# A change to a kernel

A Trainium2 kernel in Tile for eight cores. Each change is traced through the code before it is run; then its result is given, and at the end why.

## The inputs

From the reference program:

~~~python
D_MODEL = 1024
BATCH = 1
SEQ = 1024
DEPTH = 1
D_MIX = D_MODEL
D_CONV = D_MIX // 2
CONV_GROUPS = 8
D_GLA = D_MIX - D_CONV
GLA_HEADS = 4
HEAD_V = D_GLA // GLA_HEADS
HEAD_K = HEAD_V // 2
D_GLA_K = GLA_HEADS * HEAD_K
GATE_RANK = 16
GATE_NORMALIZER = 16.0
CHUNK = 64
D_FF = 2816
CONV_WIDTH = 3
EPS = 1e-6
SPLIT_SIZES = (D_CONV, D_CONV, D_CONV,
               D_GLA_K, D_GLA_K, D_GLA, D_GLA,
               GATE_RANK, GATE_RANK)
D_IN = sum(SPLIT_SIZES)
kernel_name = "hybrid_shortconv_gla_convffn_encoder"
_drawn_inputs = setup_float32
def setup_float32(seed: int = 0) -> dict:
    key = jax.random.key(0)
    ks = jax.random.split(key, 20)
    f32 = jnp.float32
    nrm = lambda k, shape, scale: jax.random.normal(k, shape, f32) * scale
    gain = lambda k, shape: 1.0 + 0.05 * jax.random.normal(k, shape, f32)
    return {
        "x": jax.random.normal(ks[0], (BATCH, SEQ, D_MODEL), f32),
        "norm_mix_pre": gain(ks[1], (DEPTH, D_MODEL)),
        "norm_mix_post": gain(ks[2], (DEPTH, D_MODEL)),
        "norm_ffn_pre": gain(ks[3], (DEPTH, D_MODEL)),
        "norm_ffn_post": gain(ks[4], (DEPTH, D_MODEL)),
        "w_in": nrm(ks[5], (DEPTH, D_MODEL, D_IN), D_MODEL ** -0.5),
        "conv_a": nrm(ks[6], (DEPTH, CONV_WIDTH, D_CONV), CONV_WIDTH ** -0.5),
        "gate_up_fwd": nrm(ks[7], (DEPTH, GATE_RANK, D_GLA_K), GATE_RANK ** -0.5),
        "gate_bias_fwd": nrm(ks[8], (DEPTH, D_GLA_K), 0.1),
        "gate_up_bwd": nrm(ks[9], (DEPTH, GATE_RANK, D_GLA_K), GATE_RANK ** -0.5),
        "gate_bias_bwd": nrm(ks[10], (DEPTH, D_GLA_K), 0.1),
        "gla_head_norm": gain(ks[11], (DEPTH, HEAD_V)),
        "w_out": nrm(ks[12], (DEPTH, D_MIX, D_MODEL), D_MIX ** -0.5),
        "w_up": nrm(ks[13], (DEPTH, D_MODEL, 2 * D_FF), D_MODEL ** -0.5),
        "conv_ffn": nrm(ks[14], (DEPTH, CONV_WIDTH, 2 * D_FF), CONV_WIDTH ** -0.5),
        "w_down": nrm(ks[15], (DEPTH, D_FF, D_MODEL), D_FF ** -0.5),
    }
def setup_float32(seed=0):
    import zlib
    import numpy as np
    out = dict(_drawn_inputs(seed))
    spreads = {}
    factors = {'gate_bias_fwd': 4.621, 'gate_bias_bwd': 4.306}
    for name, (base, spread) in spreads.items():
        noise = np.random.default_rng([zlib.crc32(name.encode()), seed]).standard_normal(out[name].shape)
        drawn = base * np.exp(spread * noise) if base else spread * noise
        out[name] = jnp.asarray(drawn.astype(out[name].dtype))
    for name, factor in factors.items():
        out[name] = (out[name] * factor).astype(out[name].dtype)
    return out
def setup_inputs():
    return {k: jnp.asarray(v).astype(jnp.bfloat16) for k, v in setup_float32(0).items()}
~~~

## The kernel

This version passes the check below.

~~~python
import math
import concourse.bass as bass
from concourse import mybir
from concourse.libnrt import (
    TRN2_NUM_CORES_PER_NODE,
    PhysicalAddress,
    get_dma_mask_from_physical,
    logical_to_physical_core_id,
)
from concourse.kernels.custom_comms.operand import DstId, remote_transfer
BF = mybir.dt.bfloat16
F32 = mybir.dt.float32
ACT = mybir.ActivationFunctionType
OP = mybir.AluOpType
ET = mybir.EngineType
P = 128
T = 1024
D = 1024
KT = 8
DFF = 2816
HF = DFF // 2
NF = HF // P
EPS = 1e-6
OWN = 130
OWX = 132
def input_shard_spec():
    return {
        "gate_up_fwd": (None, None, ("core_a", "core_b")),
        "gate_up_bwd": (None, None, ("core_a", "core_b")),
        "gate_bias_fwd": (None, ("core_a", "core_b")),
        "gate_bias_bwd": (None, ("core_a", "core_b")),
    }
class Peers:
    def __init__(self, arm):
        self.r = arm.logical % 8
        self.base = arm.logical - self.r
        self.par = arm.node_id_4 & 1
        self.me = arm.pa.phys
    def phys(self, r):
        return logical_to_physical_core_id(self.base + r, self.par, trn_type="TRN2")
    def mask(self, r):
        return get_dma_mask_from_physical(self.me, self.phys(r))
    def mask_from(self, a, b):
        return get_dma_mask_from_physical(self.phys(a), self.phys(b))
    def send(self, r, mask, sem, src, dst):
        pa = PhysicalAddress.from_phys(self.phys(r))
        return remote_transfer(
            dst_ids=[DstId(rid=pa.rid, pnc=pa.pnc)],
            dma_engine_mask=mask,
            remote_sem=sem.sem,
            src=src,
            dst=dst,
        )
    def spread(self, n=2):
        taken, masks = 0, {}
        order = sorted(range(8), key=lambda d: bin(self.mask(d)).count("1"))
        for d in order:
            free = self.mask(d) & ~taken
            mine = [e for e in range(16) if free >> e & 1][:n]
            assert len(mine) == n
            masks[d] = sum(1 << e for e in mine)
            taken |= masks[d]
        return masks
def kernel(tc, ins, outs):
    nc = tc.nc
    x = ins["x"][0]
    w_in = ins["w_in"][0]
    w_out = ins["w_out"][0]
    w_up = ins["w_up"][0]
    w_down = ins["w_down"][0]
    out = outs[0][0]
    groups = [list(range(8))]
    pid = nc.partition_id()
    head = pid // 2
    u = pid % 2
    import contextlib
    with contextlib.ExitStack() as st:
        st.enter_context(nc.allow_low_precision("bf16 operands"))
        st.enter_context(nc.allow_non_contiguous_dma("weight column slices"))
        const = st.enter_context(tc.sbuf_pool(name="const", bufs=1))
        wts = st.enter_context(tc.sbuf_pool(name="wts", bufs=1))
        act = st.enter_context(tc.sbuf_pool(name="act", bufs=1))
        work = st.enter_context(tc.sbuf_pool(name="work", bufs=2))
        psum = st.enter_context(tc.psum_pool(name="ps", bufs=8))
        def ps(shape, dt=F32):
            return psum.tile(shape, dt, tag="ps", name="ps")
        mst = contextlib.ExitStack()
        mix = mst.enter_context(tc.sbuf_pool(name="mix", bufs=1))
        def after(inst, other):
            tc.add_manual_dep(
                inst.ins, other.ins.name,
                mybir.DependencyInfo(mybir.DependencyClass.Sync, mybir.DependencyReason.DATA),
                reason="bounded prefetch",
            )
        xts = [mix.tile([P, D], BF, tag="xt", bufs=8, name="xt") for _ in range(8)]
        xw = act.tile([P, D], BF, name="xw")
        prowA = const.tile([10, P], BF, name="prowA")
        wr = mix.tile([P, KT, 224], BF, tag="wr", name="wr")
        w_in_k = w_in.rearrange("(k p) c -> p k c", p=P)
        for i in range(8):
            nc.sync.dma_start(out=xts[i][:], in_=x[i * P:(i + 1) * P, :])
            if i == 0:
                nc.sync.dma_start(out=prowA[0:8, :], in_=ins["norm_mix_pre"][0].rearrange("(k p) -> k p", p=P))
            if i == 1:
                nc.sync.dma_start(out=wr[:, :, 0:64], in_=w_in_k[:, :, bass.ds(pid * 64 + 2048, 64)])
                nc.sync.dma_start(out=wr[:, :, 64:96], in_=w_in_k[:, :, 3072:3104])
        nc.sync.dma_start(out=wr[:, :, 160:224], in_=w_in_k[:, :, bass.ds(head * 64 + 1792, 64)])
        nc.sync.dma_start(out=wr[:, :, 96:160], in_=w_in_k[:, :, bass.ds(head * 64 + 1536, 64)])
        nc.sync.dma_start(out=xw[:], in_=x[bass.ds(pid * P, P), :])
        nc.scalar.preload_act_table_set("natural_log_exp_and_others")
        warm = mix.tile([P, D], BF, tag="junk", bufs=1, name="junk")
        nc.vector.memset(warm[:], 0.0)
        wps = ps([P, 512])
        for _ in range(4):
            nc.tensor.matmul(wps[:], warm[:, 0:P], warm[:, 0:512], start=True, stop=True)
        ident = const.tile([P, P], BF, name="ident")
        nc.gpsimd.memset(ident[:], 1.0)
        nc.gpsimd.affine_select(
            out=ident[:], in_=ident[:], pattern=[[1, P]], compare_op=OP.is_equal,
            fill=0.0, base=0, channel_multiplier=-1,
        )
        prow = const.tile([102, P], BF, name="prow")
        gup = const.tile([32, P], BF, name="gup")
        nc.gpsimd.memset(gup[:], 0.0)
        gp = nc.gpsimd
        gp.dma_start(out=prowA[8:9, 0:64], in_=ins["gate_bias_fwd"][0:1, :])
        gp.dma_start(out=prowA[8:9, 64:128], in_=ins["gate_bias_bwd"][0:1, :])
        gp.dma_start(out=gup[0:16, 0:64], in_=ins["gate_up_fwd"][0])
        gp.dma_start(out=gup[16:32, 64:128], in_=ins["gate_up_bwd"][0])
        gp.dma_start(out=prowA[9:10, :], in_=ins["gla_head_norm"][0:1, :])
        w2 = wts.tile([P, KT, 2048], BF, tag="wbig", name="w2")
        cf = ins["conv_ffn"][0]
        rows = [
            (66, 78, ins["conv_a"][0].rearrange("t (k p) -> (t k) p", p=P)),
            (78, 86, ins["norm_mix_post"][0].rearrange("(k p) -> k p", p=P)),
            (86, 94, ins["norm_ffn_pre"][0].rearrange("(k p) -> k p", p=P)),
            (94, 102, ins["norm_ffn_post"][0].rearrange("(k p) -> k p", p=P)),
        ]
        for t in range(3):
            rows.append((11 * t, 11 + 11 * t, cf[t, bass.ds(u * HF, HF)].rearrange("(k p) -> k p", p=P)))
            rows.append((33 + 11 * t, 44 + 11 * t, cf[t, bass.ds(u * HF + DFF, HF)].rearrange("(k p) -> k p", p=P)))
        for c0, s0 in ((1536, 2560), (1792, 2816), (0, 512), (512, 1024), (1024, 0), (256, 768), (768, 1280), (1280, 256)):
            nc.sync.dma_start(out=w2[:, :, c0:c0 + 256], in_=w_in_k[:, :, s0:s0 + 256])
            for a, b, src in rows[:2]:
                nc.sync.dma_start(out=prow[a:b, :], in_=src)
            rows = rows[2:]
        dgp = const.tile([P, KT, P], BF, name="dgp")
        wo = wts.tile([P, KT, D], BF, tag="wmid", name="wo")
        wo_v = w_out.rearrange("(k p) c -> p k c", p=P)
        pieces = []
        for k2 in range(8):
            pieces.append(nc.sync.dma_start(out=wo[:, k2:k2 + 1, :], in_=wo_v[:, k2:k2 + 1, :]))
        wug = wts.tile([P, KT, HF], BF, name="wug")
        wuv = wts.tile([P, KT, HF], BF, name="wuv")
        w_up_k = w_up.rearrange("(k p) c -> p k c", p=P)
        def bounded(inst, n=3):
            after(inst, pieces[-n])
            pieces.append(inst)
        held = []
        for c0 in range(0, HF, 256):
            n = min(256, HF - c0)
            for wt, o0 in ((wug, 0), (wuv, DFF)):
                d_ = nc.sync.dma_start(out=wt[:, :, c0:c0 + n], in_=w_up_k[:, :, bass.ds(u * HF + (o0 + c0), n)])
                bounded(d_)
                if len(pieces) == 9:
                    held.append(d_)
        ones_d = const.tile([P, P], BF, name="ones_d")
        nc.vector.memset(ones_d[:], 1.0 / D)
        ones_e = const.tile([P, P], BF, name="ones_e")
        nc.vector.memset(ones_e[:], 1.0 / P)
        sgn = const.tile([P, 2], F32, name="sgn")
        nc.vector.memset(sgn[0:64, 0:1], 1.0 / 16)
        nc.vector.memset(sgn[64:128, 0:1], -1.0 / 16)
        nc.vector.memset(sgn[0:64, 1:2], -1.0 / 16)
        nc.vector.memset(sgn[64:128, 1:2], 1.0 / 16)
        epsc = const.tile([P, 1], F32, name="epsc")
        nc.vector.memset(epsc[:], EPS)
        mhalf = const.tile([P, 2], F32, name="mhalf")
        nc.vector.memset(mhalf[:], -0.5)
        lnq = const.tile([P, 1], F32, name="lnq")
        nc.vector.memset(lnq[:], math.log(0.125))
        g_pre_t = const.tile([P, 8], F32, name="g_pre_t")
        g_pre = g_pre_t[:]
        pB = const.tile([P, 2], F32, name="pB")
        bias = pB[:, 0:1]
        hnorm = pB[:, 1:2]
        def gpre():
            ptp = ps([P, 8], BF)
            nc.tensor.transpose(ptp[:], prowA[0:8, :], ident[0:8, 0:8])
            nc.vector.tensor_copy(g_pre_t[:], ptp[:])
        def biases():
            ptb = ps([P, 10], BF)
            nc.tensor.transpose(ptb[:], prowA[:], ident[0:10, 0:10])
            nc.vector.tensor_copy(pB[:], ptb[:, 8:10])
        def rsqrt(dst, src, eps, tmp=None):
            t_ = dst if tmp is None else tmp
            nc.scalar.activation(t_, src, ACT.Ln, bias=epsc[:] if eps else 0.0)
            nc.scalar.activation(dst, t_, ACT.Exp, scale=-0.5)
        o_got = act.tile([P, 4, OWN], BF, name="o_got")
        h2 = act.tile([P, KT, OWN], BF, name="h2")
        g_got = act.tile([P, NF, P], BF, name="g_got")
        cst = st.enter_context(contextlib.ExitStack())
        cc = cst.enter_context(
            tc.collective(replica_groups=groups, shared_outs=[o_got[:], h2[:], g_got[:]], sems=3)
        )
        s_o, s_h, s_g = cc.sems
        def arms():
            return tc.SwitchCoreId([ET.Pool], n=TRN2_NUM_CORES_PER_NODE)
        wa = wts.tile([P, KT, 224], BF, name="wa")
        def wv():
            nc.vector.tensor_tensor(
                wa[:, :, 0:96], wr[:, :, 0:96], g_pre.unsqueeze(2).broadcast_to([P, KT, 96]), OP.mult)
        def wqk():
            nc.gpsimd.tensor_tensor(
                wa[:, :, 96:224], wr[:, :, 96:224], g_pre.unsqueeze(2).broadcast_to([P, KT, 128]), OP.mult)
        dup = const.tile([P, 2, 2, 64], BF, name="dup")
        for a in range(2):
            nc.gpsimd.tensor_copy(dup[:, a, :, :], ident[:, 64 * a:64 * a + 64].unsqueeze(1).broadcast_to([P, 2, 64]))
        xT = act.tile([P, KT, T + 4], BF, tag="xT", name="xT")
        nc.vector.memset(xT[:, :, 0:2], 0.0)
        nc.vector.memset(xT[:, :, T + 2:T + 4], 0.0)
        ms = const.tile([P, 9], F32, name="ms")
        rs = const.tile([P, 9], F32, name="rs")
        rs2 = const.tile([P, 8], F32, name="rs2")
        vtok = mix.tile([P, 8, 64], BF, name="vtok")
        lrT = mix.tile([32, T + 1], BF, name="lrT")
        nc.vector.memset(lrT[:, 0:1], 0.0)
        X = mix.tile([P, T], F32, name="X")
        Xc = X[:].rearrange("p (c t) -> p c t", t=P)
        q_in = mix.tile([P, T], BF, name="q_in")
        k_in = mix.tile([P, T], BF, name="k_in")
        ktok = mix.tile([P, 8, P], BF, name="ktok")
        lnx = const.tile([P, 9], F32, name="lnx")
        qk = [None] * 4
        lrps = [None] * 2
        vls = [None] * 8
        grs = [None] * 8
        lrts = [None] * 8
        def stats(i, eng=nc.scalar):
            src = xts[i] if i < 8 else xw
            vec = eng is nc.vector
            junk = mix.tile([P, D], BF, tag="junkv" if vec and i < 8 else "junk", bufs=1, name="junk")
            if vec:
                nc.vector.scalar_tensor_tensor(junk[:], src[:], 1.0 / D, src[:], OP.mult, OP.mult, accum_out=ms[:, i:i + 1])
            else:
                nc.scalar.activation(junk[:], src[:], ACT.Square, scale=1.0 / 32, accum_out=ms[:, i:i + 1])
        def roots(i, n=1):
            rsqrt(rs[:, i:i + n], ms[:, i:i + n], EPS, tmp=lnx[:, i:i + n])
        def rootp(i):
            nc.gpsimd.tensor_scalar(lnx[:, i:i + 2], ms[:, i:i + 2], EPS, 0.0, OP.add, OP.add)
            nc.gpsimd.tensor_tensor(rs[:, i:i + 2], lnx[:, i:i + 2], mhalf[:], OP.pow)
        def root2(i):
            nc.gpsimd.tensor_tensor(rs2[:, i:i + 2], rs[:, i:i + 2], rs[:, i:i + 2], OP.mult)
        def transp(i):
            xt = xts[i]
            tp = ps([P, KT, P], BF)
            for k in range(KT):
                nc.tensor.transpose(tp[:, k, :], xt[:, k * P:(k + 1) * P], ident[:])
            nc.vector.tensor_copy(xT[:, :, 2 + i * P:2 + (i + 1) * P], tp[:])
        def vlm(i):
            if i % 2 == 0:
                vt_ = ps([P, 192 + P])
                vls[i] = vls[i + 1] = vt_[:, 0:192].rearrange("p (a c) -> p a c", a=2)
                grs[i] = grs[i + 1] = vt_[:, 192:192 + P]
            vl = vls[i][:, i % 2, :]
            for k in range(KT):
                nc.tensor.matmul(vl, xT[:, k, 2 + i * P:2 + (i + 1) * P], wa[:, k, 0:96], start=k == 0, stop=k == KT - 1)
        def gram(i):
            for k in range(KT):
                xc = xT[:, k, 2 + i * P:2 + (i + 1) * P]
                nc.tensor.matmul(grs[i], xc, xc, start=k == 0, stop=k == KT - 1)
        def gdiag(i):
            gd = mix.tile([P, P], BF, tag="gd", bufs=2, name="gd")
            nc.vector.scalar_tensor_tensor(gd[:], grs[i], 1.0 / D, ident[:], OP.mult, OP.mult, accum_out=ms[:, i:i + 1])
        def lrt_(i):
            lrt = mix.tile([P, 32], BF, tag="lrt", bufs=3, name="lrt")
            nc.scalar.activation(lrt[:], vls[i][:, i % 2, 64:96], ACT.Copy, scale=rs[:, i:i + 1])
            lrts[i] = lrt
        def vt(i):
            nc.vector.tensor_tensor(
                vtok[:, i:i + 2, :], vls[i][:, :, 0:64], rs2[:, i:i + 2].unsqueeze(2).broadcast_to([P, 2, 64]), OP.mult)
        def lrm(i):
            hf = i // 4
            if i % 4 == 0:
                lrps[hf] = ps([32, 512], BF)
            nc.tensor.transpose(lrps[hf][:, (i % 4) * P:(i % 4 + 1) * P], lrts[i][:], ident[:])
            if i % 4 == 3:
                nc.scalar.copy(lrT[:, 1 + hf * 512:1 + (hf + 1) * 512], lrps[hf][:])
        kqp, kqs = [None] * 2, [None] * 2
        def kqm(hf, k0, k1):
            if k0 == 0:
                kqp[hf] = ps([P, 512])
            for k in range(k0, k1):
                nc.tensor.matmul(
                    kqp[hf][:], wa[:, k, 96:224],
                    xT[:, k, 2 + hf * 512:2 + (hf + 1) * 512], start=k == 0, stop=k == KT - 1)
        def kqc(hf):
            kqs[hf] = mix.tile([P, 512], BF, tag="kqs", bufs=2, name="kqs")
            nc.scalar.copy(kqs[hf][:], kqp[hf][:])
        def kqd(hf):
            for a in (1, 0):
                qk[2 * hf + a] = ps([P, 512])
                nc.tensor.matmul(qk[2 * hf + a][:], dup[:, a, :, :].rearrange("p d f -> p (d f)"), kqs[hf][:], start=True, stop=True)
        pres = [None] * 2
        eqk = [None] * 2
        def prem(hf):
            pre = ps([P, 512])
            nc.tensor.matmul(pre[0:64, :], gup[:, 0:64], lrT[:, 1 + hf * 512:513 + hf * 512], start=True, stop=True)
            nc.tensor.matmul(pre[64:128, :], gup[:, 64:128], lrT[:, hf * 512:512 + hf * 512], start=True, stop=True)
            pres[hf] = pre
        abs_, mns = [None] * 2, [None] * 2
        def gate_abs(hf):
            ab = mix.tile([P, 512], F32, tag="ab", bufs=2, name="ab")
            nc.scalar.activation(ab[:], pres[hf][:], ACT.Abs, bias=bias)
            abs_[hf] = ab
        def gate_ex(hf):
            nc.scalar.activation(abs_[hf][:], abs_[hf][:], ACT.Exp, scale=-1.0)
        def gate_ln(hf):
            nc.scalar.activation(abs_[hf][:], abs_[hf][:], ACT.Ln, bias=1.0)
        def gate_min(hf):
            mn = mix.tile([P, 512], F32, tag="mn", bufs=2, name="mn")
            nc.vector.tensor_scalar(mn[:], pres[hf][:], bias, 0.0, OP.add, OP.min)
            mns[hf] = mn
        def gate_scan(hf):
            sl = slice(hf * 512, (hf + 1) * 512)
            mn = mns[hf]
            nc.vector.tensor_tensor_scan(
                X[:, sl], mn[:], abs_[hf][:], 0.0 if hf == 0 else X[:, 511:512], OP.add, OP.subtract)
        def gate_dd(hf):
            dd = mns[hf][:].rearrange("p (c t) -> p c t", t=P)
            nc.vector.tensor_tensor(
                dd, Xc[:, 4 * hf:4 * hf + 4, :],
                Xc[:, 4 * hf:4 * hf + 4, 64:65].broadcast_to([P, 4, P]), OP.subtract,
            )
        eks, eqs = [None] * 2, [None] * 2
        def gate_ek(hf):
            eks[hf] = mix.tile([P, 512], BF, tag="ee", bufs=4, name="ek")
            nc.scalar.activation(eks[hf][:], mns[hf][:], ACT.Exp, scale=sgn[:, 1:2])
        def gate_eq(hf):
            eqs[hf] = mix.tile([P, 512], BF, tag="ee", bufs=4, name="eq")
            nc.scalar.activation(eqs[hf][:], mns[hf][:], ACT.Exp, scale=sgn[:, 0:1], bias=lnq[:])
        def kscaled(hf):
            sl = slice(hf * 512, (hf + 1) * 512)
            nc.vector.tensor_tensor(k_in[:, sl], qk[2 * hf + 1][:], eks[hf][:], OP.mult)
        def qscaled(hf):
            sl = slice(hf * 512, (hf + 1) * 512)
            nc.vector.tensor_tensor(q_in[:, sl], qk[2 * hf][:], eqs[hf][:], OP.mult)
        def ktm(hf):
            kt = ps([P, 4, P], BF)
            for c in range(4):
                nc.tensor.transpose(kt[:, c, :], k_in[:, (4 * hf + c) * P:(4 * hf + c + 1) * P], ident[:])
            nc.scalar.copy(ktok[:, 4 * hf:4 * hf + 4, :], kt[:])
        am = mix.tile([P, 2, 8, P], BF, tag="wr", name="am")
        scs = {}
        def scm(hf, d):
            sc = ps([P, 4, P])
            for c in range(4):
                cs = slice((4 * hf + c) * P, (4 * hf + c + 1) * P)
                nc.tensor.matmul(sc[:, c, :], k_in[64 * d:64 * d + 64, cs], q_in[64 * d:64 * d + 64, cs], start=True, stop=True)
            scs[hf, d] = sc
        def amc(hf, d):
            dst = am[:, d, 4 * hf:4 * hf + 4, :]
            if d == 0 or hf == 0:
                nc.scalar.copy(dst, scs[hf, d][:])
            else:
                nc.vector.tensor_copy(dst, scs[hf, d][:])
            sg = 1 if d == 0 else -1
            nc.gpsimd.affine_select(
                out=dst, in_=dst, pattern=[[0, 4], [sg, P]], compare_op=OP.is_ge,
                fill=0.0, base=0, channel_multiplier=-sg,
            )
        hO = act.tile([P, KT, OWX], BF, name="hO")
        xo = act.tile([P, KT, OWX], BF, name="xo")
        ms0 = const.tile([P, OWN], F32, name="ms0")
        emr = const.tile([P, OWN], BF, name="emr")
        rown = const.tile([P, OWX], F32, name="rown")
        def own_x():
            nc.gpsimd.tensor_copy(xo[:], xT[:, :, bass.ds(pid * P, OWX)])
            sq = mix.tile([P, KT, OWX], BF, tag="junk", bufs=1, name="junk")
            nc.vector.tensor_tensor(sq[:], xo[:], xo[:], OP.mult)
            nc.gpsimd.tensor_tensor(hO[:], xo[:], g_pre.unsqueeze(2).broadcast_to([P, KT, OWX]), OP.mult)
            return sq
        def own_ms(sq):
            msp = ps([P, OWX])
            for k in range(KT):
                nc.tensor.matmul(msp[:], ones_d[:], sq[:, k, :], start=k == 0, stop=k == KT - 1)
            return msp
        def own_ln(msp):
            nc.scalar.activation(rown[:], msp[:], ACT.Ln, bias=epsc[:])
        def own_exp(msp):
            nc.scalar.activation(rown[:], rown[:], ACT.Exp, scale=-0.5)
        def own_m(msp):
            nc.scalar.activation(ms0[:], msp[:, 1:131], ACT.Identity, bias=epsc[:])
        def own_scale():
            nc.gpsimd.tensor_tensor(hO[:], hO[:], rown[:].unsqueeze(1).broadcast_to([P, KT, OWX]), OP.mult)
        arg = const.tile([P, 2, 8], F32, name="arg")
        fac = const.tile([P, 2, 8], F32, name="fac")
        dec = const.tile([P, 8], F32, name="dec")
        kvs = mix.tile([P, 8, 64], F32, tag="ab", bufs=2, name="ab")
        sp = mix.tile([P, 8, 64], BF, name="sp")
        osb = mix.tile([P, 8, OWN], BF, tag="junkv", bufs=1, name="junk")[0:64, :, :]
        def args():
            nc.gpsimd.tensor_tensor(arg[0:64, 0, 1:8], Xc[0:64, 1:8, 64], Xc[0:64, 0:7, 127], OP.subtract)
            nc.gpsimd.tensor_tensor(arg[64:128, 0, 0:7], Xc[64:128, 0:7, 64], Xc[64:128, 1:8, 0], OP.subtract)
            nc.gpsimd.tensor_tensor(arg[0:64, 1, :], Xc[0:64, :, 127], Xc[0:64, :, 64], OP.subtract)
            nc.gpsimd.tensor_tensor(arg[64:128, 1, ::-1], Xc[64:128, :, 0], Xc[64:128, :, 64], OP.subtract)
        def facs():
            nc.scalar.activation(fac[:], arg[:], ACT.Exp, scale=sgn[:, 0:1])
        def decs():
            nc.gpsimd.tensor_tensor(dec[0:64, :], fac[0:64, 0, :], fac[0:64, 1, :], OP.mult)
            nc.gpsimd.tensor_tensor(dec[64:128, :], fac[64:128, 0, ::-1], fac[64:128, 1, :], OP.mult)
        kvh = []
        def kvm(hf):
            if hf == 0:
                kvh.append(ps([P, 8, 64]))
            kv = kvh[0]
            for c in range(4 * hf, 4 * hf + 4):
                nc.tensor.matmul(kv[0:64, c, :], ktok[:, c, 0:64], vtok[:, c, :], start=True, stop=True)
                nc.tensor.matmul(kv[64:128, 7 - c, :], ktok[:, c, 64:128], vtok[:, c, :], start=True, stop=True)
        def states(fills):
            kv = kvh[0]
            nc.vector.tensor_tensor(kvs[:], kv[:], fac[:, 1, :].unsqueeze(2).broadcast_to([P, 8, 64]), OP.mult)
            for n in range(1, 7):
                nc.vector.scalar_tensor_tensor(kvs[:, n, :], kvs[:, n - 1, :], dec[:, n:n + 1], kvs[:, n, :], OP.mult, OP.add)
                if n < 5:
                    spc(n - 1)
                fills[n]()
            nc.vector.tensor_tensor(
                sp[0:64, 5:8, :], kvs[0:64, 4:7, :], fac[0:64, 0, 5:8].unsqueeze(2).broadcast_to([64, 3, 64]), OP.mult)
            nc.vector.tensor_tensor(
                sp[64:128, 0:3, :], kvs[64:128, 6:3:-1, :], fac[64:128, 0, 0:3].unsqueeze(2).broadcast_to([64, 3, 64]), OP.mult)
        def spc(n):
            nc.scalar.mul(sp[0:64, n + 1, :], kvs[0:64, n, :], fac[0:64, 0, n + 1:n + 2])
            nc.scalar.mul(sp[64:128, 6 - n, :], kvs[64:128, n, :], fac[64:128, 0, 6 - n:7 - n])
        ops_ = [None] * 2
        def om(hf):
            op = ps([64, 4, P])
            for c in range(4):
                cc_ = 4 * hf + c
                nc.tensor.matmul(op[:, c, :], vtok[:, cc_, :], am[:, 0, cc_, :], start=c == 0, stop=False, skip_group_check=True)
                nc.tensor.matmul(op[:, c, :], vtok[:, cc_, :], am[:, 1, cc_, :], start=False, stop=False, skip_group_check=True)
            ops_[hf] = op
        def oi(hf):
            op = ops_[hf]
            for c in range(4):
                cc_ = 4 * hf + c
                cs = slice(cc_ * P, (cc_ + 1) * P)
                nc.tensor.matmul(op[:, c, :], sp[:, cc_, :], q_in[:, cs], start=False, stop=True, skip_group_check=True)
        def oc(hf):
            op = ops_[hf]
            if hf == 0:
                cp = nc.scalar.copy
                cp(osb[0:64, 0:4, 1:129], op[:])
                cp(osb[0:64, 1:5, 0], op[:, :, 127])
                return cp(osb[0:64, 0:3, 129], op[:, 1:4, 0])
            cp = nc.vector.tensor_copy
            cp(osb[0:64, 4:8, 1:129], op[:])
            cp(osb[0:64, 5:8, 0], op[:, 0:3, 127])
            return cp(osb[0:64, 3:7, 129], op[:, :, 0])
        yT = act.tile([P, KT, OWN], BF, name="yT")
        cv = act.tile([P, 4, 3, OWX], BF, name="cv")
        mcv = act.tile([P, 4, OWX], BF, name="mcv")
        dg = act.tile([P, 3, 4, P], BF, name="dg")
        sgo = act.tile([P, 4, OWN], BF, name="sgo")
        pT = const.tile([P, 102], F32, name="pT")
        pgs = [None] * 2
        egs = [None] * 2
        def params():
            ptp2 = ps([P, 102], BF)
            nc.tensor.transpose(ptp2[:], prow[:], ident[0:102, 0:102])
            nc.vector.tensor_copy(pT[:], ptp2[:])
        def convm(j):
            pj = ps([P, 3, OWX])
            for a in range(3):
                c0 = 512 * a + j * P
                for k in range(KT):
                    nc.tensor.matmul(pj[:, a, :], w2[:, k, c0:c0 + P], hO[:, k, :], start=k == 0, stop=k == KT - 1)
            nc.scalar.copy(cv[:, j, :, :], pj[:])
            nc.gpsimd.tensor_tensor(mcv[:, j, :], cv[:, j, 0, :], cv[:, j, 1, :], OP.mult)
        def diag(j, n):
            for t in range(3):
                nc.gpsimd.tensor_tensor(
                    dg[:, t, j:j + n, :], ident[:].unsqueeze(1).broadcast_to([P, n, P]),
                    pT[:, 66 + 4 * t + j:66 + 4 * t + j + n].unsqueeze(2).broadcast_to([P, n, P]), OP.mult)
        def convt(j, n):
            yp = ps([P, n, OWN])
            for jj in range(n):
                for t in range(3):
                    nc.tensor.matmul(yp[:, jj, :], dg[:, t, j + jj, :], mcv[:, j + jj, t:t + OWN], start=t == 0, stop=t == 2)
            nc.vector.tensor_tensor(yT[:, j:j + n, :], yp[:], cv[:, j:j + n, 2, 1:131], OP.mult)
        def gom(j2):
            pg = ps([P, 2, OWN])
            for jj in range(2):
                c0 = 1536 + (2 * j2 + jj) * P
                for k in range(KT):
                    nc.tensor.matmul(pg[:, jj, :], w2[:, k, c0:c0 + P], hO[:, k, 1:131], start=k == 0, stop=k == KT - 1)
            pgs[j2] = pg
        def goa(j2):
            eg = work.tile([P, 2, OWN], F32, tag="eg", bufs=2, name="eg")
            nc.scalar.activation(eg[:], pgs[j2][:], ACT.Abs)
            nc.scalar.activation(eg[:], eg[:], ACT.Exp, scale=-1.0)
            nc.scalar.activation(eg[:], eg[:], ACT.Ln, bias=1.0)
            egs[j2] = eg
        def gob(j2):
            eg, pg = egs[j2], pgs[j2]
            nc.vector.scalar_tensor_tensor(eg[:], pg[:], 0.0, eg[:], OP.min, OP.subtract)
            nc.scalar.activation(eg[:], eg[:], ACT.Exp)
        def goc(j2):
            nc.vector.scalar_tensor_tensor(sgo[:, 2 * j2:2 * j2 + 2, :], egs[j2][:], hnorm, pgs[j2][:], OP.mult, OP.mult)
        def warmup(n):
            wt_ = ps([P, 512])
            for _ in range(n):
                nc.tensor.matmul(wt_[:], ident[:], w2[:, 0, 0:512], start=True, stop=True)
        V, A = nc.vector, nc.scalar
        with tc.manual_schedule(engines={ET.PE, ET.Activation, ET.DVE, ET.Pool}):
            nc.gpsimd.memset(arg[:], 0.0)
            nc.gpsimd.memset(sp[:], 0.0)
            nc.gpsimd.memset(osb[0:64, 0, 0:1], 0.0)
            nc.gpsimd.memset(osb[0:64, 7, OWN - 1:OWN], 0.0)
            transp(0)
            gpre()
            stats(0)
            transp(1)
            stats(1)
            rootp(0)
            root2(0)
            wv()
            transp(2)
            stats(2)
            vlm(0)
            vlm(1)
            lrt_(0)
            lrt_(1)
            transp(3)
            vlm(2)
            lrm(0)
            lrm(1)
            stats(4)
            transp(4)
            vlm(3)
            gram(3)
            gdiag(3)
            stats(6)
            rootp(2)
            root2(2)
            wqk()
            vt(0)
            transp(5)
            vlm(4)
            stats(7)
            lrt_(2)
            lrt_(3)
            transp(6)
            vlm(5)
            gram(5)
            gdiag(5)
            vt(2)
            lrm(2)
            lrm(3)
            roots(4, 2)
            transp(7)
            vlm(6)
            biases()
            prem(0)
            lrt_(4)
            lrt_(5)
            kqm(0, 0, 2)
            roots(6, 2)
            vlm(7)
            root2(4)
            sq = own_x()
            root2(6)
            lrm(4)
            lrm(5)
            gate_abs(0)
            kqm(0, 2, 4)
            lrt_(6)
            lrt_(7)
            gate_ex(0)
            gate_min(0)
            lrm(6)
            lrm(7)
            msp = own_ms(sq)
            gate_ln(0)
            gate_scan(0)
            prem(1)
            gate_abs(1)
            own_ln(msp)
            kqm(0, 4, 8)
            gate_ex(1)
            own_exp(msp)
            own_scale()
            kqm(1, 0, 8)
            gate_ln(1)
            own_m(msp)
            gate_min(1)
            gate_dd(0)
            gate_scan(1)
            kqc(0)
            gate_ek(0)
            kqc(1)
            gate_eq(0)
            kqd(0)
            kqd(1)
            gate_dd(1)
            args()
            gate_ek(1)
            gate_eq(1)
            facs()
            decs()
            nc.gpsimd.tensor_scalar(emr[:], ms0[:], EPS, 0.0, OP.mult, OP.add)
            kscaled(0)
            vt(4)
            kscaled(1)
            qscaled(0)
            vt(6)
            qscaled(1)
            gom(0)
            ktm(0)
            params()
            ktm(1)
            scm(0, 0)
            scm(0, 1)
            diag(0, 2)
            kvm(0)
            kvm(1)
            amc(0, 0)
            amc(0, 1)
            scm(1, 0)
            scm(1, 1)
            gom(1)
            g_post, g_ffn = pT[:, 78:86], pT[:, 86:94]
            ones_x = const.tile([P, KT, P], BF, name="ones_x")
            ones_z = const.tile([P, KT, P], BF, name="ones_z")
            gpf = const.tile([P, KT], F32, name="gpf")
            xog = act.tile([P, KT, OWN], BF, name="xog")
            side = []
            for m in range(KT):
                side.append((ones_x[:, m, :], ones_d[:], g_post[:, m:m + 1], 2.0))
                side.append((ones_z[:, m, :], ones_d[:], g_post[:, m:m + 1], g_post[:, m:m + 1]))
            def fill(n, eng=nc.vector):
                for _ in range(min(n, len(side))):
                    dst, src, a, b = side.pop(0)
                    eng.tensor_scalar(dst, src, a, b, OP.mult, OP.mult)
            def xogp(a, b):
                for m in range(a, b):
                    nc.gpsimd.tensor_scalar(xog[:, m, :], xo[:, m, 1:131], g_ffn[:, m:m + 1], 0.0, OP.mult, OP.add)
            nop = lambda: None
            states({1: lambda: amc(1, 0), 2: lambda: amc(1, 1), 3: nop, 4: nop, 5: nop, 6: nop})
            fill(8)
            nc.gpsimd.tensor_tensor(gpf[:], g_post, g_ffn, OP.mult)
            convm(0)
            om(0)
            om(1)
            goa(0)
            oi(0)
            oi(1)
            oc(0)
            oc_last = oc(1)
            after(held[0], oc_last)
            diag(2, 2)
            for arm in arms():
                pe = Peers(arm)
                masks = pe.spread()
                hh, uu = pe.r // 2, pe.r % 2
                cc.remote_dma_fused([
                    pe.send(d, masks[d], s_o, osb[0:64, d, :], o_got[64 * uu:64 * uu + 64, hh, :]) for d in range(8)
                ])
            goa(1)
            gob(0)
            gob(1)
            convm(1)
            goc(0)
            goc(1)
            xogp(0, 4)
            convm(2)
            convt(0, 2)
            convm(3)
            zps = [ps([P, 3, OWN]) for _ in range(3)]
            grp = ((0, 3), (3, 3), (6, 2))
            def zm(g, ks):
                g0, gn = grp[g]
                for m in range(gn):
                    for k in ks:
                        nc.tensor.matmul(
                            zps[g][:, m, :], wo[:, k, (g0 + m) * P:(g0 + m + 1) * P], yT[:, k, :],
                            start=m == 0 and k == 0, stop=k == KT - 1, skip_group_check=True)
            cc.wait_inc(s_o, 16, acquire=[o_got[:]])
            osq = act.tile([P, 4, OWN], BF, name="osq")
            og = act.tile([P, 4, OWN], BF, name="og")
            rh = act.tile([P, 4, OWN], BF, name="rh")
            osq_i = nc.vector.tensor_tensor(osq[:], o_got[:], o_got[:], OP.mult)
            pms = []
            for j2 in range(2):
                pm = ps([P, 2, OWN])
                for jj in range(2):
                    nc.tensor.matmul(pm[:, jj, :], ones_e[:], osq[:, 2 * j2 + jj, :], start=True, stop=False)
                    nc.tensor.matmul(pm[:, jj, :], ones_e[:], emr[:], start=False, stop=True)
                pms.append(pm)
            nc.vector.tensor_tensor(og[:], o_got[:], sgo[:], OP.mult)
            for j2 in range(2):
                lt = work.tile([P, 2, OWN], F32, tag="eg", bufs=2, name="eg")
                rsqrt(rh[:, 2 * j2:2 * j2 + 2, :], pms[j2][:], 0.0, tmp=lt[:])
            for g in range(3):
                zm(g, (0, 1))
            convt(2, 1)
            convt(3, 1)
            for k in (2, 3):
                for g in range(3):
                    zm(g, (k,))
            for j2 in range(2):
                nc.vector.tensor_tensor(
                    yT[:, 4 + 2 * j2:6 + 2 * j2, :], og[:, 2 * j2:2 * j2 + 2, :], rh[:, 2 * j2:2 * j2 + 2, :], OP.mult)
            xogp(4, KT)
            fill(8)
        mst.close()
        ffn = st.enter_context(tc.sbuf_pool(name="ffn", bufs=1, reuse_waits="tile"))
        zg = ffn.tile([P, KT, OWN], BF, name="zg")
        zf = ffn.tile([P, KT, OWN], BF, name="zf")
        zq = ffn.tile([P, KT, OWN], BF, name="zq")
        zb = ffn.tile([P, KT, OWN], BF, name="zb")
        xz = ffn.tile([P, NF * P], BF, tag="gb", name="gb")[:, 0:KT * OWN].rearrange("p (k t) -> p k t", k=KT)
        with tc.manual_schedule(engines={ET.PE, ET.Activation, ET.DVE, ET.Pool}):
            s1, s2, s3 = ps([P, OWN]), ps([P, OWN]), ps([P, OWN])
            sums = {1: (s1, zq, lambda m: ones_d[:]), 2: (s2, xz, lambda m: ones_x[:, m, :]), 3: (s3, zq, lambda m: ones_z[:, m, :])}
            def sm(a, g):
                dst, src, w_ = sums[a]
                g0, gn = grp[g]
                for m in range(g0, g0 + gn):
                    nc.tensor.matmul(dst[:], w_(m), src[:, m, :], start=m == 0, stop=m == KT - 1)
            for g, (g0, gn) in enumerate(grp):
                zm(g, (4, 5, 6, 7))
                gs = slice(g0, g0 + gn)
                if g == 2:
                    nc.scalar.activation(zq[:, gs, :], zps[g][:, 0:gn, :], ACT.Square)
                nc.scalar.copy(zb[:, gs, :], zps[g][:, 0:gn, :])
                if g < 2:
                    nc.vector.tensor_tensor(zq[:, gs, :], zb[:, gs, :], zb[:, gs, :], OP.mult)
                nc.vector.tensor_tensor(xz[:, gs, :], zb[:, gs, :], xo[:, gs, 1:131], OP.mult)
                nc.gpsimd.tensor_tensor(zf[:, gs, :], zb[:, gs, :], gpf[:, gs].unsqueeze(2).broadcast_to([P, gn, OWN]), OP.mult)
            for a, g in ((1, 0), (3, 0), (2, 0), (1, 1), (3, 1), (1, 2), (3, 2), (2, 1), (2, 2)):
                sm(a, g)
            dz = const.tile([P, OWN], F32, name="dz")
            dzb = const.tile([P, OWN], BF, name="dzb")
            lnz = const.tile([P, OWN], F32, name="lnz")
            rzb = const.tile([P, OWN], BF, name="rzb")
            s0 = const.tile([P, OWN], F32, name="s0")
            nc.scalar.activation(lnz[:], s1[:], ACT.Ln, bias=epsc[:])
            nc.scalar.activation(dz[:], lnz[:], ACT.Exp, scale=0.5)
            nc.scalar.activation(dzb[:], lnz[:], ACT.Exp, scale=0.5)
            nc.vector.scalar_tensor_tensor(s0[:], s1[:], EPS, ms0[:], OP.add, OP.mult)
            nc.vector.tensor_tensor(s0[:], s0[:], s3[:], OP.add)
            s4 = const.tile([P, OWN], F32, name="s4")
            xs = ffn.tile([P, NF * P], BF, tag="ga", name="ga")[:, 0:KT * OWN].rearrange("p (k t) -> p k t", k=KT)
            def zstep(eng, a, b, add):
                if add:
                    eng.tensor_tensor(zf[:, a:b, :], zf[:, a:b, :], xs[:, a:b, :], OP.add)
                else:
                    eng.tensor_tensor(xs[:, a:b, :], xog[:, a:b, :], dzb[:].unsqueeze(1).broadcast_to([P, b - a, OWN]), OP.mult)
            zstep(nc.gpsimd, 0, 2, False)
            zstep(nc.gpsimd, 0, 2, True)
            nc.vector.tensor_tensor(s4[:], s2[:], dz[:], OP.mult)
            zstep(nc.vector, 2, 5, False)
            nc.vector.tensor_tensor(s0[:], s0[:], s4[:], OP.add)
            rx = const.tile([P, OWN], BF, name="rx")
            lnr = const.tile([P, OWN], F32, name="lnr")
            rsqrt(rx[:], s0[:], 0.0, tmp=lnr[:])
            nc.scalar.activation(rzb[:], lnz[:], ACT.Exp, scale=-0.5)
            warmup(6)
            zstep(nc.vector, 5, 8, False)
            zstep(nc.vector, 2, 5, True)
            zstep(nc.vector, 5, 8, True)
            h2o = ffn.tile([P, KT, OWN], BF, name="h2o")
            for a in range(2):
                ks = slice(4 * a, 4 * a + 4)
                h2_last = nc.vector.tensor_tensor(h2o[:, ks, :], zf[:, ks, :], rx[:].unsqueeze(1).broadcast_to([P, 4, OWN]), OP.mult)
            for g0, gn in grp:
                zp = zps[g0 // 3]
                for m in range(gn):
                    zg_last = nc.scalar.mul(zg[:, g0 + m, :], zb[:, g0 + m, :], g_post[:, g0 + m:g0 + m + 1])
            nc.scalar.preload_act_table_set("silu_and_others")
            nc.gpsimd.tensor_tensor(
                dgp[:], ident[:].unsqueeze(1).broadcast_to([P, KT, P]),
                pT[:, 94:102].unsqueeze(2).broadcast_to([P, KT, P]), OP.mult)
        x2 = ffn.tile([P, KT, P], BF, name="x2")
        x2t = ffn.tile([P, D], BF, name="x2t")
        all_a = ffn.tile([P, 4, D], BF, name="all_a")
        all_b = ffn.tile([P, 4, D], BF, name="all_b")
        for arm in arms():
            pe = Peers(arm)
            cc.remote_dma_fused([pe.send(pe.r ^ 1, pe.mask(pe.r ^ 1), s_h, h2o[:], h2[:])])
        cc.wait_inc(s_h, 16, acquire=[h2[:]])
        wda = wts.tile([P, 16, D], BF, tag="wbig", name="wda")
        wdb = wts.tile([P, 6, D], BF, tag="wmid", name="wdb")
        def wd(k):
            return wda[:, k, :] if k < 16 else wdb[:, k - 16, :]
        for k in range(2 * NF):
            first = u * HF + k * P if k < NF else HF - u * HF + (k - NF) * P
            d_ = nc.sync.dma_start(out=wd(k), in_=w_down[bass.ds(first, P), :])
            bounded(d_, 4)
            if k == 0:
                after(d_, zg_last)
        g_own = ffn.tile([P, NF * P], BF, tag="ga", name="ga")[:].rearrange("p (k t) -> p k t", k=NF)
        g_oth = ffn.tile([P, NF * P], BF, tag="gb", name="gb")[:].rearrange("p (k t) -> p k t", k=NF)
        ups = {}
        def up_own(i, half):
            wt = (wug, wuv)[half]
            up = ps([P, 2, OWN])
            for k in range(KT):
                nc.tensor.matmul(up[:, 0, :], wt[:, k, i * P:(i + 1) * P], h2o[:, k, :], start=k == 0, stop=k == KT - 1, skip_group_check=True)
            ups[i, half] = up
        def up_peer(i, half):
            wt = (wug, wuv)[half]
            up = ups[i, half]
            for k in range(KT):
                nc.tensor.matmul(up[:, 1, :], wt[:, k, i * P:(i + 1) * P], h2[:, k, :], start=k == 0, stop=k == KT - 1, skip_group_check=True)
        for i in range(3):
            for half in range(2):
                up_own(i, half)
        for t_, e_ in ((all_a, nc.vector), (all_b, nc.gpsimd)):
            after(e_.memset(t_[:].rearrange("p a b -> p (a b)").bitcast(F32), 0.0), h2_last)
        nc.vector.tensor_tensor(x2[:], zg[:, :, 1:129], rzb[:, 1:129].unsqueeze(1).broadcast_to([P, KT, P]), OP.mult)
        xp = ps([P, D], BF)
        for m in range(KT):
            nc.tensor.transpose(xp[:, m * P:(m + 1) * P], x2[:, m, :], ident[:])
        nc.vector.tensor_tensor(x2t[:], xp[:], xw[:], OP.add)
        for i in range(NF):
            us = []
            for half in range(2):
                if i >= 3:
                    up_own(i, half)
                up_peer(i, half)
                up = ups[i, half]
                b0 = 33 * half + i
                w = [pT[:, b0 + 11 * t:b0 + 11 * t + 1] for t in range(3)]
                cu = ffn.tile([P, 2, P], F32, tag="cu%d" % half, bufs=2, name="cu")
                nc.scalar.activation(cu[:], up[:, :, 1:129], ACT.Copy, scale=w[1])
                if half == 1 and i < 8:
                    cw = ffn.tile([P, 2, P], BF, tag="cw", bufs=2, name="cw")
                    nc.scalar.activation(cw[:], up[:, :, 0:128], ACT.Copy, scale=w[0])
                else:
                    cw = None
                    nc.vector.scalar_tensor_tensor(cu[:], up[:, :, 0:128], w[0], cu[:], OP.mult, OP.add)
                nc.vector.scalar_tensor_tensor(cu[:], up[:, :, 2:130], w[2], cu[:], OP.mult, OP.add)
                us.append(cu)
            if cw is not None:
                nc.gpsimd.tensor_tensor(us[1][:], us[1][:], cw[:], OP.add)
            sg_ = ffn.tile([P, 2, P], F32, tag="sg", bufs=2, name="sg")
            silu_last = nc.scalar.activation(sg_[:], us[0][:], ACT.Silu)
            pool_ = nc.vector if i == NF - 1 else nc.gpsimd
            g_last = pool_.tensor_tensor(g_oth[:, i, :], sg_[:, 1, :], us[1][:, 1, :], OP.mult)
            pool_.tensor_tensor(g_own[:, i, :], sg_[:, 0, :], us[1][:, 0, :], OP.mult)
            if i in (3, 7, 10):
                a = {3: 0, 7: 4, 10: 8}[i]
                for arm in arms():
                    pe = Peers(arm)
                    cc.remote_dma_fused([
                        pe.send(pe.r ^ 1, pe.mask(pe.r ^ 1), s_g, g_oth[:, a:i + 1, :], g_got[:, a:i + 1, :])
                    ])
        cc.wait_inc(s_g, 48, acquire=[g_got[:]])
        cst.close()
        cc = cst.enter_context(tc.collective(replica_groups=groups, shared_outs=[all_a[:], all_b[:]], sems=4))
        s_f = cc.sems
        with tc.issue_after(silu_last.ins):
            nc.scalar.preload_act_table_set("natural_log_exp_and_others")
        y2 = [[ps([P, 4, 64]) for _ in range(2)] for _ in range(2)]
        st = [None] * 2
        tpp = [None] * 2
        r2 = const.tile([P, 2], F32, name="r2")
        fin = ffn.tile([P, D], BF, name="fin")
        yb = ffn.tile([P, 2, KT, 64], BF, name="yb")
        ysq = ffn.tile([P, 2, KT, 64], BF, name="ysq")
        yr = ffn.tile([P, 512], BF, name="yr")
        alls = (all_a, all_b)
        def down(h, k0, k1):
            for k in range(k0, k1):
                src = (g_own[:, k, 64 * h:64 * h + 64] if k < NF else g_got[:, k - NF, 64 * h:64 * h + 64])
                for m in range(KT):
                    nc.tensor.matmul(
                        y2[h][m // 4][:, m % 4, :], wd(k)[:, m * P:(m + 1) * P], src,
                        start=k == 0 and m % 4 == 0, stop=k == 2 * NF - 1, skip_group_check=True)
        def evac(h):
            nc.vector.tensor_copy(yb[:, h, 0:4, :], y2[h][0][:])
            nc.scalar.activation(ysq[:, h, 4:8, :], y2[h][1][:], ACT.Square)
            nc.vector.tensor_copy(yb[:, h, 4:8, :], y2[h][1][:])
            nc.scalar.activation(ysq[:, h, 0:4, :], y2[h][0][:], ACT.Square)
        def turn(h):
            rows = slice(64 * h, 64 * h + 64)
            st[h] = ps([P, 1])
            tpp[h] = [ps([P, 512]) for _ in range(2)]
            for m in range(4):
                nc.tensor.matmul(tpp[h][0][rows, m * P:(m + 1) * P], yb[:, h, m, :], dgp[:, m, :], start=True, stop=True)
            for m in (4, 5, 6, 7, 0, 1, 2, 3):
                nc.tensor.matmul(st[h][rows, :], ysq[:, h, m, :], ones_d[:, 0:1], start=m == 4, stop=m == 3)
            for m in range(4, KT):
                nc.tensor.matmul(tpp[h][1][rows, (m - 4) * P:(m - 3) * P], yb[:, h, m, :], dgp[:, m, :], start=True, stop=True)
        def last(h):
            rows = slice(64 * h, 64 * h + 64)
            rsqrt1_ = r2[rows, 0:1]
            nc.scalar.activation(r2[rows, 1:2], st[h][rows, :], ACT.Ln, bias=epsc[rows, :])
            nc.scalar.activation(rsqrt1_, r2[rows, 1:2], ACT.Exp, scale=-0.5)
            nc.scalar.activation(yr[rows, :], tpp[h][1][rows, :], ACT.Copy, scale=rsqrt1_)
            nc.vector.scalar_tensor_tensor(fin[rows, 0:512], tpp[h][0][rows, :], rsqrt1_, x2t[rows, 0:512], OP.mult, OP.add)
            nc.vector.tensor_tensor(fin[rows, 512:1024], yr[rows, :], x2t[rows, 512:1024], OP.add)
        def give(h):
            rows = slice(64 * h, 64 * h + 64)
            for arm in arms():
                pe = Peers(arm)
                if pe.r != 0:
                    q = pe.r % 2
                    cc.remote_dma_fused([
                        pe.send(0, pe.mask(0), s_f[2 * h + q], fin[rows, :], alls[h][64 * q:64 * q + 64, pe.r // 2, :])
                    ])
                elif h == 0:
                    cc.wait_entry_barrier(synchronizes=[])
        ov = out.rearrange("(j q h t) f -> h q t j f", j=4, q=2, h=2)
        def store(h):
            nc.sync.dma_start(out=ov[h, 0, :, 0, :], in_=fin[64 * h:64 * h + 64, :])
            for q in range(2):
                for arm in arms():
                    pe = Peers(arm)
                    if pe.r == 0:
                        n = sum(bin(pe.mask_from(a, 0)).count("1") for a in range(q, 8, 2) if a)
                        cc.wait_inc(s_f[2 * h + q], n, acquire=[alls[h][64 * q:64 * q + 64, :, :]])
                j0 = 1 - q
                nc.sync.dma_start(out=ov[h, q, :, j0:4, :], in_=alls[h][64 * q:64 * q + 64, j0:4, :])
        with tc.manual_schedule(engines={ET.PE, ET.Activation, ET.DVE}):
            down(0, 0, NF)
            down(1, 0, 6)
            down(0, NF, 2 * NF)
            evac(0)
            down(1, 6, NF)
            turn(0)
            last(0)
            down(1, NF, 2 * NF)
            evac(1)
            turn(1)
            last(1)
        for h in range(2):
            give(h)
        for h in range(2):
            store(h)
~~~

## The check

Each version is built for the chip and then run in the instruction-level simulator with its race detector on. The run must end, and the outputs must be finite and agree with the reference within bounds. A version can fail by a data race, a semaphore race, a deadlock, NaN or inf, wrong values, a read of memory that it has not written, or a refusal by the build. The simulator fills memory that was never written with NaN and refuses most reads of bytes that still belong to an earlier tile. Tile gives a tile its slot at its first write; tiles of one tag take their slots in the order in which the code first writes them, while other ready work may be reordered; a deadlock over slots is found when the kernel is built.

## Change 1, to the kernel above

~~~diff
--- before.py
+++ after.py
@@ -234,12 +234,11 @@
         qk = [None] * 4
         lrps = [None] * 2
         vls = [None] * 8
-        grs = [None] * 8
         lrts = [None] * 8
         def stats(i, eng=nc.scalar):
             src = xts[i] if i < 8 else xw
             vec = eng is nc.vector
-            junk = mix.tile([P, D], BF, tag="junkv" if vec and i < 8 else "junk", bufs=1, name="junk")
+            junk = mix.tile([P, D], BF, tag="junk", bufs=1, name="junk")
             if vec:
                 nc.vector.scalar_tensor_tensor(junk[:], src[:], 1.0 / D, src[:], OP.mult, OP.mult, accum_out=ms[:, i:i + 1])
             else:
@@ -259,19 +258,10 @@
             nc.vector.tensor_copy(xT[:, :, 2 + i * P:2 + (i + 1) * P], tp[:])
         def vlm(i):
             if i % 2 == 0:
-                vt_ = ps([P, 192 + P])
-                vls[i] = vls[i + 1] = vt_[:, 0:192].rearrange("p (a c) -> p a c", a=2)
-                grs[i] = grs[i + 1] = vt_[:, 192:192 + P]
+                vls[i] = vls[i + 1] = ps([P, 2, 96])
             vl = vls[i][:, i % 2, :]
             for k in range(KT):
                 nc.tensor.matmul(vl, xT[:, k, 2 + i * P:2 + (i + 1) * P], wa[:, k, 0:96], start=k == 0, stop=k == KT - 1)
-        def gram(i):
-            for k in range(KT):
-                xc = xT[:, k, 2 + i * P:2 + (i + 1) * P]
-                nc.tensor.matmul(grs[i], xc, xc, start=k == 0, stop=k == KT - 1)
-        def gdiag(i):
-            gd = mix.tile([P, P], BF, tag="gd", bufs=2, name="gd")
-            nc.vector.scalar_tensor_tensor(gd[:], grs[i], 1.0 / D, ident[:], OP.mult, OP.mult, accum_out=ms[:, i:i + 1])
         def lrt_(i):
             lrt = mix.tile([P, 32], BF, tag="lrt", bufs=3, name="lrt")
             nc.scalar.activation(lrt[:], vls[i][:, i % 2, 64:96], ACT.Copy, scale=rs[:, i:i + 1])
@@ -284,8 +274,8 @@
             if i % 4 == 0:
                 lrps[hf] = ps([32, 512], BF)
             nc.tensor.transpose(lrps[hf][:, (i % 4) * P:(i % 4 + 1) * P], lrts[i][:], ident[:])
-            if i % 4 == 3:
-                nc.scalar.copy(lrT[:, 1 + hf * 512:1 + (hf + 1) * 512], lrps[hf][:])
+        def lrcp(hf):
+            nc.scalar.copy(lrT[:, 1 + hf * 512:1 + (hf + 1) * 512], lrps[hf][:])
         kqp, kqs = [None] * 2, [None] * 2
         def kqm(hf, k0, k1):
             if k0 == 0:
@@ -532,64 +522,64 @@
             lrt_(0)
             lrt_(1)
             transp(3)
+            stats(3)
             vlm(2)
             lrm(0)
             lrm(1)
             stats(4)
             transp(4)
-            vlm(3)
-            gram(3)
-            gdiag(3)
-            stats(6)
             rootp(2)
             root2(2)
-            wqk()
-            vt(0)
+            vlm(3)
+            stats(5)
             transp(5)
             vlm(4)
-            stats(7)
             lrt_(2)
             lrt_(3)
+            vt(0)
             transp(6)
             vlm(5)
-            gram(5)
-            gdiag(5)
-            vt(2)
             lrm(2)
             lrm(3)
             roots(4, 2)
+            stats(6)
             transp(7)
+            vt(2)
             vlm(6)
             biases()
+            lrcp(0)
             prem(0)
+            stats(7, V)
+            kqm(0, 0, 2)
             lrt_(4)
             lrt_(5)
-            kqm(0, 0, 2)
+            vlm(7)
+            wqk()
+            sq = own_x()
             roots(6, 2)
-            vlm(7)
             root2(4)
-            sq = own_x()
             root2(6)
+            lrt_(6)
+            lrt_(7)
             lrm(4)
             lrm(5)
+            kqm(0, 2, 4)
             gate_abs(0)
-            kqm(0, 2, 4)
-            lrt_(6)
-            lrt_(7)
-            gate_ex(0)
             gate_min(0)
             lrm(6)
             lrm(7)
+            lrcp(1)
+            gate_ex(0)
             msp = own_ms(sq)
-            gate_ln(0)
-            gate_scan(0)
             prem(1)
             gate_abs(1)
+            gate_ln(0)
             own_ln(msp)
+            own_exp(msp)
+            own_scale()
+            gate_scan(0)
             kqm(0, 4, 8)
             gate_ex(1)
-            own_exp(msp)
-            own_scale()
             kqm(1, 0, 8)
             gate_ln(1)
             own_m(msp)
@@ -601,6 +591,7 @@
             kqc(1)
             gate_eq(0)
             kqd(0)
+            gom(0)
             kqd(1)
             gate_dd(1)
             args()
@@ -615,7 +606,6 @@
             qscaled(0)
             vt(6)
             qscaled(1)
-            gom(0)
             ktm(0)
             params()
             ktm(1)
~~~

### Trace

1. The hunks in order.
- `grs`, `gram`, `gdiag` and the tag `gd` go. `junkv` is no longer used by `stats`, so all its scratch takes tag `junk` (bufs=1).
- `vlm` takes `ps([P, 2, 96])` instead of a 320-column tile, still one bank.
- `lrm` loses its copy; the new `lrcp(hf)` writes `lrT`.
- In the schedule, `stats(3)`, `stats(5)`, `stats(6)` and `stats(7, V)` are placed anew, and `vt(0)`, `vt(2)`, `vlm(3)`, `vlm(7)`, `lrt_(6)`, `lrt_(7)`, `own_x`, the gate steps and the own steps move.
- `wqk()` moves from after `root2(2)` to after `vlm(7)`. `kqm(0, 0, 2)` moves to just after `stats(7, V)`.
- `gom(0)` moves from after `qscaled(1)` to between `kqd(0)` and `kqd(1)`.

2. Are all nine-column statistics still written before use? `ms` columns 0, 1, 2 and 4 keep their `stats`. Column 3 comes from `stats(3)` before `rootp(2)`, which reads 2:4. Column 5 comes from `stats(5)` before `roots(4, 2)`. Columns 6 and 7 come from `stats(6)` and `stats(7, V)` before `roots(6, 2)`. Column 8 is unread in both versions. `root2(4)` and `root2(6)` follow their roots, and precede `vt(4)` and `vt(6)`. Every column has a writer.

3. Can the single `junk` slot stall? The order is warm, `stats` 0, 1, 2, 3, 4, 5, 6 on ScalarE, 7 on VectorE, then `sq`. `stats(7, V)` waits for ScalarE's `stats(6)`, which needs only `xts[6]`. `sq` waits for the VectorE instruction in front of it. `sq` is read by `own_ms` on TensorE, and no later `junk` tile follows. No cycle. The tag `junkv` remains for `osb`, 8*130*2 = 2080 bytes, now its only tile; its corner memsets and `oc` writes are as before.

4. Do the `lrt` tiles (bufs=3) deadlock? `lrt_(4)`, `lrt_(5)`, `lrt_(6)` hold three slots, and `lrt_(7)` is written before `lrm(4)` in the code. `lrt_(7)` on ScalarE waits for the slot of tile 4, freed by `lrm(4)` on TensorE. TensorE's work ahead of it is `kqm(0, 0, 2)` and `vlm(7)`; `lrm(4)` itself needs only `lrts[4]` and a bank for `lrps[1]`. None of these waits for ScalarE's `lrt_(7)`. The wait is met.

5. Is `lrT` complete when read? `lrcp(0)` follows `lrm(0)` to `lrm(3)` and writes columns 1 to 512; `prem(0)` reads 0:512 and 1:513, with column 0 from the memset. `lrcp(1)` follows `lrm(7)` and precedes `prem(1)`, which reads from 512 on. Closed by those two calls.

6. PSUM slots, eight of one bank. At `vlm(6)` the tiles of 4/5 and 6/7 are live, and `lrps[0]` until `lrcp(0)`. Adding `pres[0]` and `kqp[0]` gives 4, and `lrps[1]` gives 5. `gate_min(0)` and `lrcp(1)` bring it to 3; `msp`, `pres[1]`, `kqp[1]` bring it to 6. `own_m`, `gate_min(1)`, `kqc(0)`, `kqc(1)` bring it to 2. `kqd(0)` makes 4, `gom(0)` 5, `kqd(1)` 7. Then `kscaled(0)`, `vt(4)`, `kscaled(1)` and the rest drain it. The peak of 7 fits in 8.

7. The banks' bits: `vlm(3)` starts with `start=True` in the bank that holds the finished tile-2 result. The Trainium skill's PSUM page says that such a matmul clears written-bits over the bank but no data. Tile 2's accumulation has ended, so its data stay. The same holds for 5 and 7. `gom(0)` at its new place reads `hO` after `own_scale()`, and `w2` by its load; its group is alone in its bank.

8. Who writes `wa[:, k, 96:224]` before `kqm(0, 0, 2)`? The reader is
`nc.tensor.matmul(kqp[hf][:], wa[:, k, 96:224], xT[...])` for k = 0 and 1. `wa` is allocated once in `wts` with its own tag. Its writers are `wv()`, which fills `wa[:, :, 0:96]`, and `wqk()`, which fills `wa[:, :, 96:224]`. In the changed sequence the calls run `prem(0)`, `stats(7, V)`, `kqm(0, 0, 2)`, `lrt_(4)`, `lrt_(5)`, `vlm(7)`, `wqk()`. So the first two matmuls of the key/query product name bytes whose only writer comes later in the code.

9. Could a dependency rescue the order? Dependencies follow the tile's access history as traced. When `kqm(0, 0, 2)` is traced, no write overlaps columns 96 to 223, so no read-after-write edge exists. `wqk()` is traced afterwards and instead gains a write-after-read edge: it waits for the two matmuls. The read therefore comes first on every schedule. Because that edge orders the pair, it is no data race.

10. What is in those bytes? `wa` is the sole tile of its slot in `wts`, so no earlier tile's data lie there. They are never-written memory, filled with NaN by the simulator. For k = 0 and 1 the weights of all 128 columns are unwritten. `kqm(0, 2, 4)` and `kqm(0, 4, 8)` come after `wqk()` and read good weights, but they accumulate with `start` false on the bad partial sum in `kqp[0]`. From there `kqc(0)`, `kqd(0)`, `kscaled(0)` and `qscaled(0)` would carry NaN towards every output.

11. The remaining moved accesses, briefly. `own_x` reads `xT` after `transp(7)`. `gate_abs(0)` and `gate_min(0)` follow `biases()` and `prem(0)`. `gate_scan(0)` follows `gate_ln(0)` and `gate_min(0)`. `am`, which reuses the slot of `wr`, is first written in `amc(0, 0)`, well after `wqk()`. No semaphore or remote transfer is altered.

12. Weighing: steps 2 to 7 and 11 close. Steps 8 to 10 find one certain fault: `kqm(0, 0, 2)` reads the q/k columns of `wa` before `wqk()` writes them. The read of never-written memory is met first, and the NaN in `kqp[0]` is its consequence. The forecast is a failure as a read of unwritten memory, with NaN the nearest other form of report.

Verdict before the run: it reads memory that it has not written, or goes out of bounds (chance of passing: 2 in 100).

### Result

The version read memory that it had not written, or went out of bounds.

~~~text
concourse.bass_interp.WorkerFailure: Worker process crashed during simulation: 1 (exit code 1), 2 (exit code 1), 3 (exit code 1), 4 (exit code 1), 5 (exit code 1), 6 (exit code 1), 7 (exit code 1), 8 (exit code 1)
Worker 1 raised RuntimeError: Attempt to read data for sbuf tensor wa_229 (id: 37) accessed memory that's uninitialized
(The other workers' errors are in this exception's `raised`, and on stderr.)
~~~

## Trying a fix

Step 8 found this fault: `wa_229` is the tile `wa`, and the uninitialized read that worker 1 reports is `kqm(0, 0, 2)` reading columns 96 to 223 before `wqk()`. The repair has to trace that writer first; putting it directly ahead of the reader keeps every engine's own queue order.

~~~diff
--- before.py
+++ after.py
@@ -551,9 +551,9 @@
             prem(0)
             stats(7, V)
+            wqk()
             kqm(0, 0, 2)
             lrt_(4)
             lrt_(5)
             vlm(7)
-            wqk()
             sq = own_x()
             roots(6, 2)
~~~

The matmuls for k = 0 and 1 now gain a read-after-write wait on `wqk()`. No Pool call stands between its old and new place, so Pool's order stays, and the order of first writes under tag `ps` stays too. `wqk()` needs only `wr` and `g_pre` and its turn on Pool behind `root2(2)`, and none of Pool's calls up to there waits for `kqm(0, 0, 2)` or later TensorE work, so the new wait of TensorE on Pool closes no cycle. The `lrt` and PSUM counts do not change. A second fault hidden by the first is the remaining risk, and a small one. Chance of passing: 93 in 100.

The patched version passed the check.

The run confirms that the swapped order was the only fault the check met; it was not run on a chip. The patch cures the fault. The first part of `kqm` now waits for Pool's `wqk()`; all of change 1 but that one position stays. No other place needs mending. The hunks of change 1 passed only together, so none is proven alone.

## Why change 1 failed

In straight code, Tile makes a read wait for a write of the same bytes only if that write is traced before it. That rule comes from the dependency tracking by access history. Before the change, these lines were protected by calling `wqk()` after `root2(2)`, long ahead of `kqm(0, 0, 2)`.

A chip would be harmed too: by the code, two of eight terms of the key/query product for tokens 0 to 511 would use whatever SBUF held.

The trace in hindsight. The forecast of the trace was right. Step 8 decided it by matching the reader's columns with their sole writer; steps 9 and 10 fixed the order and the kind of failure.

Three side remarks need correcting. Step 2: "Every column has a writer"; column 8 of `ms` has none, which is harmless because nothing reads it. Step 7: "its group is alone in its bank"; `gom(0)` opens two groups, `jj` = 0 and 1, in `ps([P, 2, OWN])`. They run one after the other, so no partial sum is lost. Step 3: `stats(6)` "needs only `xts[6]`"; it also reuses the `junk` slot of `stats(5)` and stands behind `roots(4, 2)` on ScalarE.

The patched version keeps everything else, so for the check the `junk`, `lrt` and PSUM-slot doubts of steps 3, 4 and 6 are settled. The failing run stopped at the read, so NaN reaching the outputs was not seen.

To carry over. When a hand-scheduled kernel moves a helper that writes one column range of a shared tile, check that each call reading that range, including the first part of a split loop such as `kqm(0, 0, 2)`, still comes after it in the code.
